# A change to a kernel

A Trainium2 kernel in Tile. Each change is traced through the code before it is run; then its result is given, and at the end why.

## The inputs

From the reference program:

~~~python
D_MODEL = 1024
BATCH = 1
SEQ = 256
DEPTH = 2
CHUNK = 64
QBLK = 128
A_HEADS = 4
A_DQK = 64
A_DV = 2 * A_DQK
B_HEADS = 4
B_DH = 128
C_HEADS = 4
C_DK = 128
C_DV = 256
ROPE_BASE = 10000.0
N_BRANCH = 3
D_FF = 2816
CONV_W = 3
LN_EPS = 1e-5
ALPHA = (2 * DEPTH) ** 0.25
BETA = (8 * DEPTH) ** -0.25
SPLITS = (A_HEADS * 2 * A_DQK, A_HEADS * 2 * A_DQK, A_HEADS * A_DV,
          B_HEADS * B_DH, B_HEADS * B_DH, B_HEADS * B_DH, B_HEADS,
          C_HEADS * C_DK, C_HEADS * C_DK, C_HEADS * C_DV, C_HEADS * C_DV,
          N_BRANCH * D_MODEL)
D_IN = int(sum(SPLITS))
SPLIT_IDX = tuple(int(v) for v in np.cumsum(SPLITS)[:-1])
N_MIXERS = 2
N_EVEN = (DEPTH + 1) // 2
N_ODD = DEPTH // 2
ALPHA_2 = (2.0 * DEPTH) ** 0.25
BETA_INIT = (8.0 * DEPTH) ** -0.25
GDN_K_HEADS = 4
GDN_V_HEADS = 8
GDN_HEAD_K = 128
GDN_HEAD_V = 128
GDN_KDIM = GDN_K_HEADS * GDN_HEAD_K
GDN_VDIM = GDN_V_HEADS * GDN_HEAD_V
GDN_CONV = 4
GDN_CHUNK = 64
GDN_QKV = 2 * GDN_KDIM + GDN_VDIM
def setup_inputs(seed=0):
    out = dict(first_inputs(seed))
    for name, value in second_inputs(seed + 1).items():
        if name != "x":
            out[name + "_2"] = value
    return out
def setup_inputs(seed=0):
    import zlib
    import numpy as np
    out = dict(_drawn_inputs(seed))
    spreads = {}
    factors = {'b_in': 4.112,
     'lam_q1': 43.81,
     'lam_k1': 5.207,
     'lam_q2': 8.0,
     'lam_k2': 5.32,
     'g_diff': 8.0,
     'g_ret': 8.0,
     'b_conv': 8.0,
     'a_norm_w_2': 18.332,
     'b_b_in_2': 5.057,
     'b_sinks_2': 8.0,
     'rel_bias_2': 3.052}
    for name, (base, spread) in spreads.items():
        noise = np.random.default_rng([zlib.crc32(name.encode()), seed]).standard_normal(out[name].shape)
        drawn = base * np.exp(spread * noise) if base else spread * noise
        out[name] = __import__('jax').numpy.asarray(drawn.astype(out[name].dtype))
    for name, factor in factors.items():
        out[name] = (out[name] * factor).astype(out[name].dtype)
    return out
~~~

## The kernel

This version passes the check below. Parts that the changes do not touch are left out, as marked.

~~~python
import math
from contextlib import ExitStack, contextmanager, nullcontext
import numpy as np
import concourse.bass as bass
from concourse import mybir
from concourse.masks import make_identity
F32 = mybir.dt.float32
F32R = mybir.dt.float32r
U32 = mybir.dt.uint32
I32 = mybir.dt.int32
AF = mybir.ActivationFunctionType
ALU = mybir.AluOpType
# ... lines 13 to 17 left out
class K:
    def __init__(self, ctx, tc, nraw=5, nhl=4, nunit=18):
# ... lines 20 to 29 left out
        self.const = ctx.enter_context(tc.tile_pool(name="const", bufs=1))
# ... lines 31 to 36 left out
        self.ones = self.const.tile([128, 128], F32, name="ones")
        nc.vector.memset(self.ones, 1.0)
# ... lines 39 to 92 left out
    def split(self, raw, k, n):
# ... lines 94 to 100 left out
        if self.fresh > 2:
            for q in range(0, k, k // 2):
                qs = slice(q, q + k // 2)
                self.nc.scalar.activation(hv[:, qs], raw[:, qs], AF.Copy)
                with self.pinned(self.pow if self.fresh == 3 and q else None):
                    self.nc.gpsimd.tensor_tensor(lv[:, qs], raw[:, qs], hv[:, qs].bitcast(F32), op=ALU.subtract)
        else:
            with self.pinned(self.markA if self.fresh else None):
                self.lastA = self.nc.scalar.activation(hv, raw, AF.Copy)
# ... lines 110 to 113 left out
    def hilo(self, hi, lo, src):
        self.hiA = self.nc.scalar.activation(hi, src, AF.Copy)
# ... lines 116 to 121 left out
    def transpose_tok(self, x, t, hi=None, lo=None, f32=None, nk=8):
        nc = self.nc
        for k0 in range(0, nk, 4):
# ... lines 125 to 130 left out
            if f32 is not None:
                nc.scalar.activation(f32[k0 // 4][:, :n, t * 128:(t + 1) * 128], pt[:, :n, :], AF.Copy)
    @contextmanager
    def after(self, marks):
        with self.pinned(marks[0]), self.pinned(marks[1]):
            yield
    def marks(self):
        return self.mark, self.markA
    def param(self, dst, src):
        if self.first_load is None:
            return self.nc.gpsimd.dma_start(dst, src)
        with self.pinned(self.first_load):
            return self.nc.sync.dma_start(dst, src)
    def pinned(self, ins):
        return self.tc.issue_after(ins.ins) if ins is not None else nullcontext()
    def scale_rows(self, rt, g, b):
        self.nc.vector.tensor_tensor(rt, rt, g, op=ALU.mult)
        self.nc.vector.tensor_tensor(rt, rt, b, op=ALU.add)
class Norm:
    def __init__(self, s, x, A, B, T=None, f32=None, mid=None):
        self.s, self.x, self.A, self.B, self.T, self.f32, self.mid = s, x, A, B, T, f32, mid
        self.st = [s.sm.tile([128, 2, 6], F32, tag="st", name="st") for _ in range(2)]
    def half(self, c, t):
        s, nc = self.s, self.s.nc
        nc.vector.bn_stats(self.st[t][:, c, :], self.x[:, t, c * 512:(c + 1) * 512])
        if c == 0:
            return
        mv = s.sm.tile([128, 2], F32, tag="mv", name="mv")
        nc.vector.bn_aggr(mv, self.st[t].rearrange("p a b -> p (a b)"))
        rs = s.sm.tile([128, 1], F32, tag="rs", name="rs")
        last = nc.vector.tensor_scalar_add(rs, mv[:, 1:2], EPS)
        s.pow = nc.gpsimd.tensor_tensor(rs, rs, s.nhalf[:, :1], op=ALU.pow)
        if t:
            with s.pinned(s.last_mm):
                self.transposes(0)
            self.affine(0)
            with s.pinned(last):
                self.low(0, 0)
            if self.mid:
                self.mid(self.f32)
        for h in range(2):
            xv = self.x[:, t, h * 512:(h + 1) * 512]
            last = nc.vector.tensor_scalar(xv, xv, mv[:, 0:1], rs, op0=ALU.subtract, op1=ALU.mult)
        if t:
            with s.pinned(last):
                self.low(0, 1)
            self.transposes(1)
            self.affine(1)
            for i in range(2):
                self.low(1, i)
    def transposes(self, t):
        s, nc = self.s, self.s.nc
        self.pt = []
        for k0 in (0, 4):
            pt = s.ps.tile([128, 4, 128], F32, tag="ms", name="pt", bufs=3)
            for j in range(4):
                nc.tensor.transpose(pt[:, j, :], self.x[:, t, (k0 + j) * 128:(k0 + j + 1) * 128], s.ident)
            self.pt.append(pt)
    def affine(self, t):
        s, nc, A, B = self.s, self.s.nc, self.A, self.B
        ts = slice(t * 128, (t + 1) * 128)
        self.h = []
        for i, pt in enumerate(self.pt):
            act = t == 0 or i == 1
            h = self.f32[i][:, :, ts] if self.f32 else s.act.tile([128, 4, 128], F32, tag="tmp", name="hT", bufs=4)
            for j in range(4):
                k = i * 4 + j
                if act:
                    s.markA = nc.scalar.activation(h[:, j, :], pt[:, j, :], AF.Identity, bias=B[:, k:k + 1], scale=A[:, k:k + 1])
                else:
                    s.markD = nc.vector.tensor_scalar(h[:, j, :], pt[:, j, :], A[:, k:k + 1], B[:, k:k + 1], op0=ALU.mult, op1=ALU.add)
            self.h.append(h)
            if self.T:
                hv = self.T[0][i][:, :, ts]
                if act:
                    s.markA = nc.scalar.activation(hv, h, AF.Copy)
                else:
                    nc.vector.tensor_copy(hv, h)
    def low(self, t, i):
        if self.T:
# ... lines 211 to 217 stand in the diff
    for ci, c in enumerate(chunks):
        ps = [s.ps.tile([128, 512], F32, tag="mm", name="gm", bufs=3) for _ in range(2)]
        wsrc = w(c)
        extra = rows(c) if rows is not None else None
        pieces = []
        for k0 in range(0, nk, 4):
            n = min(4, nk - k0)
            pieces.append((k0, n))
        tail = last_split if ci == len(chunks) - 1 else first_split if ci == 0 else 0
        main = pieces[:len(pieces) - tail]
        def mms(t, k0, n, wh, wl):
            for k in range(n):
                kk = k0 + k
                s.mm3(ps[t], xh[kk // 4][:, kk % 4, t * 128:(t + 1) * 128], xl[kk // 4][:, kk % 4, t * 128:(t + 1) * 128],
                      wh[:, k, :], wl[:, k, :], start=(kk == 0), stop=(kk == nk - 1))
        for k0, n in main:
            r = s.load(wsrc[:, k0:k0 + n, :], n, 512) if first is None else first
            first = None
            for q in range(0, n, 2):
                wh, wl = s.split(r[:, q:q + 2], 2, 512)
                for t in range(2):
                    mms(t, k0 + q, 2, wh, wl)
        tl = []
        for k0, n in pieces[len(pieces) - tail:]:
            r = s.load(wsrc[:, k0:k0 + n, :], n, 512)
            for q in range(0, n, 2):
                tl.append((k0 + q, 2) + s.split(r[:, q:q + 2], 2, 512))
        for t in range(2):
            for q in tl:
                mms(t, *q)
            evac(c, t, ps[t], extra)
        s.tick(2 if nk >= 8 else 1)
def gemm_T(s, xh, xl, wsrc, evac, ncol=256):
    nc = s.nc
    r = s.load(wsrc, 8, ncol)
    ps = s.ps.tile([128, 2, 256], F32, tag="mm", name="gt", bufs=3)
    for b in range(ncol // 128):
        wh, wl = s.split(r[:, :, b * 128:(b + 1) * 128], 8, 128)
        o = ps[:, b, :]
        for k in range(8):
            a = wh[:, k, :]
            nc.tensor.matmul(o, a, xh[k // 4][:, k % 4, :], start=(k == 0), stop=False)
            nc.tensor.matmul(o, a, xl[k // 4][:, k % 4, :], start=False, stop=False)
            nc.tensor.matmul(o, wl[:, k, :], xh[k // 4][:, k % 4, :], start=False, stop=(k == 7))
    evac(ps)
    s.tick()
class Block1:
    def __init__(self, s, a):
        self.s, self.a = s, a
        nc = s.nc
        A = s.act
        self.cst = A.tile([128, CW], F32, tag="cst", name="cst")
        o = 0
        def take(n):
            nonlocal o
            v = self.cst[:, o:o + n]
            o += n
            return v
        self.tri = take(256)
        self.maskB = take(256)
        self.Dm = take(1024).rearrange("p (h q) -> p h q", h=4)
        self.cos = take(128).rearrange("p (t d) -> p t d", t=2)
        self.sin = take(128).rearrange("p (t d) -> p t d", t=2)
        self.cT = A.tile([128, 8], F32, tag="cT", name="cT")
        nc.scalar.activation(self.cT, s.craw, AF.Silu)
        self.onesr = A.tile([128, 128], F32R, tag="onesr", name="onesr")
        nc.vector.tensor_copy(self.onesr, s.ones)
        self.bada = []
        for l in range(2):
            t = A.tile([128, 48], F32, tag="bada%d" % l, name="bada")
            nc.sync.dma_start(t, a["b_adaT"][l])
            self.bada.append(t)
        self.lnc = A.tile([128, 2, 2, 2, 8], F32, tag="lnc", name="lnc")
        nc.gpsimd.dma_start(self.lnc, a["lnc"])
        self.rowi = A.tile([1, 128], F32R, tag="rowi", name="rowi")
        self.keyi = A.tile([1, 64], F32R, tag="keyi", name="keyi")
        nc.vector.tensor_copy(self.rowi, self.maskrow())
        nc.vector.tensor_scalar(self.keyi, s.ones[0:1, :64], -1e30, None, op0=ALU.mult)
    def maskrow(self):
        nc, s = self.s.nc, self.s
        r = s.act.tile([1, 128], F32, tag="mr", name="mr")
        nc.gpsimd.memset(r[:, :64], 1.0)
        nc.gpsimd.memset(r[:, 64:], 0.0)
        return r
    def brow(self, src):
        t = self.s.act.tile([128, 512], F32, tag="brow", name="brow", bufs=2)
        self.s.param(t, src.to_broadcast([128, 512]))
        return t
    def ada_acc(self, l, j, h):
        s, nc, a = self.s, self.s.nc, self.a
        c = j * 2 + h
        acc = s.act.tile([128, 512], F32, tag="adac", name="adac", bufs=1)
        for p in range(2):
            r = s.load(a["w_ada"][l, c][:, p * 4:(p + 1) * 4, :], 4, 512)
            for k in range(4):
                kk = p * 4 + k
                if kk == 0:
                    nc.vector.tensor_scalar(acc, r[:, k, :], self.cT[:, kk:kk + 1], None, op0=ALU.mult)
                else:
                    nc.vector.scalar_tensor_tensor(acc, r[:, k, :], self.cT[:, kk:kk + 1], acc, op0=ALU.mult, op1=ALU.add)
        return acc
    def ada_first(self, j, h, col):
        s, nc, a = self.s, self.s.nc, self.a
        c = j * 2 + h
        acc = [s.act.tile([128, 512], F32, tag="tmp", name="adap", bufs=4) for _ in range(2)]
        pc = s.ps.tile([128, 4, 1], F32, tag="ms", name="pc", bufs=3)
# ... lines 324 to 341 stand in the diff
    def ada_split(self, acc):
        s, nc = self.s, self.s.nc
        t = s.unit([128, 2, 512], "adahl", F32R)
        nc.scalar.activation(t[:, 0, :], acc, AF.Copy)
        nc.gpsimd.tensor_tensor(t[:, 1, :], acc, t[:, 0, :].bitcast(F32), op=ALU.subtract)
        return t
    def ada_row(self, l, j, h, t, row):
        s, nc, a = self.s, self.s.nc, self.a
        c = j * 2 + h
        b = self.brow(a["b_ada"][l:l + 1, c * 512:(c + 1) * 512])
        pm = s.ps.tile([128, 512], F32, tag="ms", name="pm", bufs=3)
        nc.tensor.matmul(pm, self.onesr, t[:, 0, :], start=True, stop=False)
        nc.tensor.matmul(pm, self.onesr, t[:, 1, :], start=False, stop=True)
        nc.vector.tensor_tensor(row[:, h * 512:(h + 1) * 512], pm, b, op=ALU.add)
    def ada_col(self, l, j, h, t, col):
        s, nc = self.s, self.s.nc
        c = j * 2 + h
        pc = s.ps.tile([128, 4, 2], F32, tag="ms", name="pc", bufs=3)
        for q in range(4):
            qs = slice(q * 128, (q + 1) * 128)
            if len(t.shape) == 2:
                nc.tensor.matmul(pc[:, q, :], t[:, qs], s.ones[:, :2], start=True, stop=True)
            else:
                nc.tensor.matmul(pc[:, q, :], t[:, 0, qs], self.onesr[:, :2], start=True, stop=False)
                nc.tensor.matmul(pc[:, q, :], t[:, 1, qs], self.onesr[:, :2], start=False, stop=True)
        cv = col[:, h * 4:(h + 1) * 4]
        bv = self.bada[l][:, c * 4:(c + 1) * 4]
        if j in (1, 4):
            nc.vector.scalar_tensor_tensor(cv, pc[:, :, 0], 1.0, bv, op0=ALU.add, op1=ALU.add)
        else:
            nc.vector.tensor_tensor(cv, pc[:, :, 0], bv, op=ALU.add)
    def ada_tasks(self, l, j, dst):
        s, out, accs = self.s, [], {}
        fin = self.ada_row if j in (2, 5) else self.ada_col
        def acc(h):
            accs[h] = self.ada_split(self.ada_acc(l, j, h))
        for h in range(2):
            out.append((s.behind(lambda h=h: acc(h)), lambda h=h: fin(l, j, h, accs[h], dst)))
        return out
    def background(self, tasks, space):
        q = []
        rest = [lambda: None] * space
        for i, (f, g) in enumerate(tasks):
            q.append(f)
            q.extend(rest)
            if i:
                q.append(tasks[i - 1][1])
        q.append(tasks[-1][1])
        self.s.bg.extend(q)
    def col(self, name):
        return self.s.sm.tile([128, 8], F32, tag="col", name=name, bufs=12)
    def lncols(self, l, i):
        return self.lnc[:, l, i, 0, :], self.lnc[:, l, i, 1, :]
    def lnrows(self, l, i):
        s, a = self.s, self.a
        g = s.unit([128, 1024], "lng")
        b = s.unit([128, 1024], "lnb")
        s.nc.gpsimd.dma_start(g, a["ln_g"][l, i:i + 1, :].to_broadcast([128, 1024]))
        s.nc.gpsimd.dma_start(b, a["ln_b"][l, i:i + 1, :].to_broadcast([128, 1024]))
        return g, b
    def fuse(self, l, i, sc1, sh):
        nc = self.s.nc
        g, b = self.lncols(l, i)
        A, B = self.col("A"), self.col("B")
        nc.vector.tensor_tensor(B, b, sc1, op=ALU.mult)
        nc.vector.tensor_tensor(B, B, sh, op=ALU.add)
        nc.vector.tensor_tensor(A, g, sc1, op=ALU.mult)
        return A, B
    def lam(self, l):
        s, nc, a = self.s, self.s.nc, self.a
        lam_init = 0.8 - 0.6 * math.exp(-0.3 * l)
        v = s.sm.tile([128, 256], F32, tag="lamv", name="lamv", bufs=1)
        s.param(v, a["lam"][l:l + 1, :].to_broadcast([128, 256]))
        v = v.rearrange("p (m x d) -> p m x d", m=2, x=2)
        pr = s.sm.tile([128, 2, 64], F32, tag="lamp", name="lamp", bufs=1)
        with s.pinned(s.lastD):
            nc.vector.tensor_tensor(pr, v[:, :, 0, :], v[:, :, 1, :], op=ALU.mult)
        e = s.sm.tile([128, 2], F32, tag="lame", name="lame", bufs=1)
        nc.vector.reduce_sum(e, pr, axis=AX.X)
        with s.after((s.lastD, s.lastA)):
# ... lines 422 to 425 left out
    def mixer(self, l, xh, xl):
# ... lines 427 to 440 left out
        def evT(dst, base, scale=None):
            def f(i):
                def ev(ps):
                    for b in range(2):
                        j = 2 * i + b
                        o = dst[j // 4][:, j % 4, :]
                        if scale is not None and j < 4:
                            nc.scalar.activation(o, ps[:, b, :], AF.Identity, bias=bTq[:, j:j + 1], scale=scale)
# ... lines 449 to 534 left out
    def attn_a(self, aT, av, nl, gd):
# ... lines 536 to 538 left out
        for t in range(2):
            kw = 128 * (t + 1)
            po = s.ps.tile([128, 4, 128], F32, tag="ms", name="po", bufs=3)
            for hp in range(2):
                p, sm = [], []
                for m in range(2):
# ... lines 545 to 555 left out
                    for j in range(2):
                        nc.scalar.activation(pm[:, j, :kw], S[:, j, :kw], AF.Exp, bias=mx[:, j:j + 1], scale=sc, accum_out=su[:, j:j + 1])
# ... lines 558 to 576 left out
    def pv(self, p, t, v, out):
# ... lines 578 to 582 left out
        nc.scalar.activation(pT[:, :t + 1, :], pt[:, :t + 1, :], AF.Copy)
        for kt in range(t + 1):
            nc.tensor.matmul(out, pT[:, kt, :], v(kt), start=(kt == 0), stop=(kt == t))
    def forget(self, l, xh, xl):
# ... lines 587 to 604 left out
        for t in range(2):
            fp = s.ps.tile([128, 4], F32, tag="ms", name="fp", bufs=3)
            nc.tensor.matmul(fp, self.tri[:, :128], logf[:, t, :], start=True, stop=(t == 0))
            if t == 1:
                nc.tensor.matmul(fp, s.ones, logf[:, 0, :], start=False, stop=True)
            nc.vector.tensor_copy(Fq[:, t, :], fp)
        nlf = s.unit([128, 2, 4, 128], "nlf")
        for t in range(2):
            for h in range(4):
                nc.vector.tensor_scalar(nlf[:, t, h, :], s.ones, logf[:, t, h:h + 1], -1.0, op0=ALU.mult, op1=ALU.mult)
# ... lines 615 to 638 left out
    def ev_rot(self, cT):
        s, nc = self.s, self.s.nc
        def ev(c, t, ps, b):
# ... lines 642 to 658 left out
            nc.scalar.activation(cT[c - 2][:, :, t * 128:(t + 1) * 128], pt, AF.Copy)
# ... lines 660 to 688 left out
    def ffn(self, l, xh, xl):
# ... lines 690 to 694 left out
        for i in range(11):
# ... lines 696 to 700 left out
            for b in range(2):
                j = 2 * i + b
                nc.scalar.activation(cv[:, b, :], u[:, b, :], AF.Identity, bias=wc[:, j, 3:4], scale=wc[:, j, 2:3])
# ... lines 704 to 726 left out
    def run(self, x, nxt):
# ... lines 728 to 732 left out
        for h in range(2):
# ... lines 734 to 747 left out
            for k in range(4):
                kk = h * 4 + k
                pk_ = xp[kk // 2][:, kk % 2, :]
                if k % 2:
                    nc.scalar.activation(hs[:, k, :], pk_, AF.Identity, bias=sh[:, kk:kk + 1], scale=sc[:, kk:kk + 1])
# ... lines 753 to 781 left out
def small_T(s, xh, xl, wh, wl, n, bias):
# ... lines 783 to 792 left out
    else:
        nc.scalar.activation(zs, o, AF.Copy)
# ... lines 795 to 823 left out
class Block2:
# ... lines 825 to 888 left out
    def gdn(self, xh, xl):
# ... lines 890 to 897 left out
        def conv(i, dst):
            def ev(u):
                cv = s.act.tile([128, 2, 256], F32, tag="tmp", name="cvg", bufs=4)
                for b in range(2):
                    j = 2 * i + b
                    nc.scalar.activation(cv[:, b, :], u[:, b, :], AF.Copy, scale=wc[:, j, 3:4])
# ... lines 904 to 919 left out
        def norms(src):
# ... lines 921 to 928 left out
            nc.scalar.activation(sn, pn[:4, :], AF.Copy)
# ... lines 930 to 1024 left out
        for t in range(2):
            for g in range(2):
# ... lines 1027 to 1030 left out
                nc.scalar.activation(nw[t][:, gr[g], :], pw, AF.Copy)
            for g in range(2):
# ... lines 1033 to 1036 left out
                nc.scalar.activation(vn[t][:, gr[g], :], pu, AF.Copy)
# ... lines 1038 to 1043 left out
        def chunk(c):
# ... lines 1045 to 1059 left out
            if c < 3:
                for g in range(2):
# ... lines 1062 to 1067 left out
                    else:
                        nc.scalar.activation(sn[:, gr[g], :], pst, AF.Copy)
# ... lines 1070 to 1080 left out
        def outs(t):
            sq = s.sm.tile([128, 8], F32, tag="sqo", name="sqo")
            sqs.append(sq)
            for g in range(2):
# ... lines 1085 to 1089 left out
                if t == 0:
                    nc.scalar.activation(ov[:64], p2[:64], AF.Copy)
# ... lines 1092 to 1213 left out
    def inverse_merge(self, A, U):
# ... lines 1215 to 1220 left out
        for t in range(2):
# ... lines 1222 to 1224 left out
            for p in range(2):
# ... lines 1226 to 1228 left out
                nc.scalar.activation(Q[lo], pq[lo], AF.Copy)
            for p in range(2):
# ... lines 1231 to 1233 left out
                nc.scalar.activation(U[t][lo, :, 64 * p + 32:64 * p + 64], pu[lo], AF.Copy, scale=-1.0)
# ... lines 1235 to 1281 left out
    def swa(self, xh, xl, dr, fill):
# ... lines 1283 to 1299 left out
        def ev_q(i):
            def ev(ps):
                for b in range(2):
                    j = 2 * i + b
                    nc.scalar.activation(qT[j // 4][:, j % 4, :], ps[:, b, :], AF.Identity, bias=bq[:, j:j + 1], scale=0.125)
# ... lines 1305 to 1358 left out
    def turn(self, c):
# ... lines 1360 to 1362 left out
        for par in range(2):
# ... lines 1364 to 1368 left out
            nc.scalar.activation(pT[:, :t + 1], pt[:, :t + 1], AF.Copy)
# ... lines 1370 to 1438 left out
class Router:
# ... lines 1440 to 1463 left out
    def route(self):
        s, nc = self.s, self.s.nc
        lgT, lg, mx, mi, mf, w, s1, s2, sel, rk, gate = self.lgT, self.lg, self.mx, self.mi, self.mf, self.w, self.s1, self.s2, self.sel, self.rk, self.gate
        nc.scalar.activation(lgT, self.pl[:8, :], AF.Copy)
# ... lines 1468 to 1482 left out
        nc.tensor.matmul(rp[:, 1, :], s.ones, sel[:, 0, :], start=False, stop=True)
        nc.tensor.matmul(rp[:, 2, :], s.ones, sel[:, 0, :], start=True, stop=False)
        nc.tensor.matmul(rp[:, 2, :], s.ones, sel[:, 1, :], start=False, stop=True)
# ... lines 1486 to 1498 left out
def moe(s, x, xT, a, out, router):
    nc, tc = s.nc, s.tc
    E = 8
    acc = [s.unit([128, 1024], "acc") for _ in range(2)]
    for t in range(2):
        nc.gpsimd.memset(acc[t], 0.0)
# ... lines 1505 to 1508 left out
    def expert(e, base, ein=None):
# ... lines 1510 to 1527 left out
        nc.scalar.activation(PT, pt, AF.Copy)
# ... lines 1529 to 1564 left out
        for t in range(2):
            for h in range(2):
# ... lines 1567 to 1569 left out
                av = acc[t][:, h * 512:(h + 1) * 512]
# ... lines 1571 to 1586 left out
    for t in range(2):
        for h in range(2):
            hs = slice(h * 512, (h + 1) * 512)
            nc.vector.scalar_tensor_tensor(acc[t][:, hs], x[:, t, hs], ALPHA, acc[t][:, hs], op0=ALU.mult, op1=ALU.add)
        rt = acc[t]
# ... lines 1592 to 1699 left out
~~~

## The check

Each version is built for the chip and then run in the instruction-level simulator with its race detector on. The run must end, and the outputs must be finite and agree with the reference within bounds. A version can fail by a data race, a semaphore race, a deadlock, NaN or inf, wrong values, a read of memory that it has not written, or a refusal by the build. The simulator fills memory that was never written with NaN and refuses most reads of bytes that still belong to an earlier tile. Tile gives a tile its slot at its first write; tiles of one tag take their slots in the order in which the code first writes them, while other ready work may be reordered; a deadlock over slots is found when the kernel is built.

## Change 1, to the kernel above

~~~diff
--- before.py
+++ after.py
@@ -211,7 +211,7 @@
             ts = slice(t * 128, (t + 1) * 128)
             hv, lv = self.T[0][i][:, :, ts], self.T[1][i][:, :, ts]
             self.s.mark = self.s.nc.vector.tensor_tensor(lv, self.h[i], hv.bitcast(F32), op=ALU.subtract)
-PEK = ((1, 2, 3), (3,))
+PEK = ((), ())
 SQB = 128 ** -0.5
 def gemm_tok(s, xh, xl, w, nk, evac, chunks, rows=None, last_split=0, first=None, first_split=0):
     nc = s.nc
@@ -324,18 +324,22 @@
         def add(w, v, start=False, stop=False):
             for q in range(4):
                 nc.tensor.matmul(pc[:, q, :], w[:, q * 128:(q + 1) * 128], v, start=start and q == 0, stop=stop and q == 3)
+        n, started = 0, False
         for p in range(2):
             r = s.load(a["w_ada"][0, c][:, p * 4:(p + 1) * 4, :], 4, 512)
             for k in range(4):
                 ck = self.cT[:, p * 4 + k:p * 4 + k + 1]
-                if k == 0:
-                    nc.scalar.activation(acc[p], r[:, k, :], AF.Copy, scale=ck)
-                elif k in PEK[p]:
-                    add(r[:, k, :], ck, start=(p == 0 and k == PEK[0][0]))
+                if k in PEK[p]:
+                    add(r[:, k, :], ck, start=not started)
+                    started = True
+                    continue
+                if n < 2:
+                    nc.scalar.activation(acc[n], r[:, k, :], AF.Copy, scale=ck)
                 else:
-                    nc.vector.scalar_tensor_tensor(acc[k % 2], r[:, k, :], ck, acc[k % 2], op0=ALU.mult, op1=ALU.add)
+                    nc.vector.scalar_tensor_tensor(acc[n % 2], r[:, k, :], ck, acc[n % 2], op0=ALU.mult, op1=ALU.add)
+                n += 1
         nc.vector.tensor_tensor(acc[0], acc[0], acc[1], op=ALU.add)
-        add(acc[0], s.ones[:, :1], stop=True)
+        add(acc[0], s.ones[:, :1], start=not started, stop=True)
         cv = col[:, h * 4:(h + 1) * 4]
         bv = self.bada[0][:, c * 4:(c + 1) * 4]
         nc.vector.scalar_tensor_tensor(cv, pc[:, :, 0], 1.0 if j == 1 else 0.0, bv, op0=ALU.add, op1=ALU.add)
~~~

### Trace

1. The diff, hunk by hunk.
 - Hunk 1 sets `PEK` from `((1, 2, 3), (3,))` to `((), ())`. It is a Python constant and touches no memory by itself.
 - Hunk 2, head: adds the Python names `n, started = 0, False` in `ada_first`.
 - Hunk 2, loop: the branch order changes. A `k` in `PEK[p]` goes to TensorE into `pc` (PSUM, tag `ms`, bufs 3). Otherwise the first two products go to ScalarE into `acc[n]` (SBUF, tag `tmp`, bufs 4, `[128, 512]` F32), and later ones go to VectorE into `acc[n % 2]`.
 - Hunk 2, tail: the last `add` takes `start=not started`. No semaphore, pool or shape is altered.

2. The loop by hand. With both tuples empty, `if k in PEK[p]` is false for all eight trips, so `add` is never called inside the loop and `started` stays False.
 - First trips: p=0, k=0 has n=0, so `activation(acc[0], r[:, 0, :], AF.Copy, scale=ck)`. Then k=1 has n=1, so `activation(acc[1], r[:, 1, :], ...)`.
 - Middle: p=0, k=2 has n=2, so VectorE does acc[0] = r*ck + acc[0]. k=3 has n=3 and goes to acc[1].
 - Second half: p=1, k=0..3 have n=4..7 and go to acc[0], acc[1], acc[0], acc[1]. The last trip is n=7 into acc[1].

 `n += 1` stands after the if/else, so it runs on each of the eight trips.

3. Is any accumulator read before it is written? The first VectorE read of acc[0] is at n=2, after the ScalarE write at n=0. The first read of acc[1] is at n=3, after the write at n=1. Both writes cover `[128, 512]`, the full tile, from `r[:, k, :]`, which is 512 wide by `s.load(..., 4, 512)`. Hence no unwritten byte is read. The cross-engine order ScalarE to VectorE comes from the tile access history, as does each VectorE read-after-write on the same accumulator.

4. Is the sum still the same number? The wanted value per column is the sum over eight k and 128 partitions of w*c. In the old code products k=1,2,3 of p=0 and k=3 of p=1 were contracted on TensorE with `ck` as moving operand, and the other four were added in SBUF and contracted with ones. Now acc[0] holds k-chunks 0, 2, 4, 6 and acc[1] holds 1, 3, 5, 7. `tensor_tensor(acc[0], acc[0], acc[1], op=ALU.add)` joins them, and `add(acc[0], s.ones[:, :1], ...)` contracts over partitions. Each chunk counts once. `ck` indexes `p * 4 + k`, giving columns 0 to 7 of `cT`, which matches the loaded slices `p * 4:(p + 1) * 4`. All of it is fp32, so only rounding order differs.

5. The PSUM flags are the risky part: does `pc` get a proper group start now that the earlier `add` calls are gone? `started` is False, so `start=not started` is True, with `stop=True`. Inside `add`:
 - q=0: start True, writes `pc[:, 0, :]`.
 - q=1, 2, 3: start False, writing columns 1, 2, 3; q=3 also carries stop.

 The Trainium skill's PSUM page states that a first-flagged matmul clears the written-bits of the whole 2 KiB bank on the quadrants it writes, and that a matmul without the flag overwrites where the bit is clear. The output has 128 partitions, so all four quadrants are cleared at q=0. Columns 1 to 3 are then clear and each receives an overwrite, not an addition onto stale data. Each column receives exactly one matmul, so nothing later depends on a set bit.

6. Could the flag clear hurt another group in the same bank? `pc` is a PSUM tile, padded to one bank, and two live tiles never share one. The four matmuls are the only ones in that bank while `pc` lives, and TensorE's matmuls start and complete in program order per the Trainium skill's tensor page. So q=0 clears before q=1 writes.

7. Operand legality of the moved work.
 - ScalarE: `acc[1]` takes the same form of instruction as `acc[0]`, out and in in SBUF, scale a `[128, 1]` F32 pointer.
 - VectorE: `scalar_tensor_tensor` with two SBUF tensors, `r[:, k, :]` and the accumulator, plus a `[128, 1]` scalar. All span 128 partitions and start at partition 0, so the different-quadrant hang condition is not met. Output equals the second input exactly, element on element, with no offset overlap.
 - TensorE: stationary `acc[0][:, q*128:(q+1)*128]` is 128 by 128 F32, moving `ones[:, :1]` is F32, written by `nc.vector.memset(self.ones, 1.0)`. Output is one fp32 column.

8. Slots. Does the new first-write order cause a cycle? Tag `tmp`: acc[0] is first written at n=0 and acc[1] at n=1, in that order, and no other `tmp` tile is written between them within `ada_first`, before or after the change. The second write merely moves ahead of the p=1 load. Tag `ms`: `pc` is first written at the final `add` instead of at p=0, k=1, but no other `ms` tile is written inside `ada_first` in the printed lines, so its place in the sequence of `ms` tiles holds. It is held for a shorter time. What `s.load` does inside is left out.

9. Do the raw tiles get freed? Each `r` of four chunks is now read by ScalarE and VectorE only (p=0: two and two; p=1: four VectorE reads). None of these reads waits on this call's `pc`, so the raw slot no longer depends directly on a PSUM slot. For its slot, acc[1]'s write can wait only for an older `tmp` tile, whose readers stand earlier in the code. No wait loops back to a later instruction of this function. SBUF growth is zero.

10. Do neighbours lean on the removed matmuls? The evacuation `scalar_tensor_tensor(cv, pc[:, :, 0], ...)` reads the four columns, all written in the final `add`, and is ordered behind them by tile tracking. It has one PSUM tensor input; `bv` is in SBUF. The old `PEK[0][0]`, which would raise on an empty tuple, is deleted from the line that used it; `k in PEK[p]` on an empty tuple is legal. Whether left-out lines index `PEK` cannot be seen, and beside `k in PEK[p]` no printed line does.

11. Weighing. No printed line leads to a fault. The riskiest new access is the final four matmuls into `pc`, now the only writers of that bank; it is closed by `start=not started` together with `start=start and q == 0`, which clears the bank once and lets the other columns overwrite. The forecast is that this version should pass, slower on VectorE but with the right values. It computes the full result, so it is not a stub.

Verdict before the run: it passes the check (chance of passing: 95 in 100).

### Result

The version passed the check.

## Why change 1 passed

A near version read memory that it had not written, or went out of bounds:

~~~text
RuntimeError: Attempt to read data for sbuf tensor adap_119 (id: 30) accessed memory that's uninitialized
~~~

From that version to this one:

~~~diff
--- before.py
+++ after.py
@@ -325,16 +325,20 @@
             for q in range(4):
                 nc.tensor.matmul(pc[:, q, :], w[:, q * 128:(q + 1) * 128], v, start=start and q == 0, stop=stop and q == 3)
+        n, started = 0, False
         for p in range(2):
             r = s.load(a["w_ada"][0, c][:, p * 4:(p + 1) * 4, :], 4, 512)
             for k in range(4):
                 ck = self.cT[:, p * 4 + k:p * 4 + k + 1]
-                if k == 0:
-                    nc.scalar.activation(acc[p], r[:, k, :], AF.Copy, scale=ck)
-                elif k in PEK[p]:
-                    add(r[:, k, :], ck, start=(p == 0 and False))
+                if k in PEK[p]:
+                    add(r[:, k, :], ck, start=not started)
+                    started = True
+                    continue
+                if n < 2:
+                    nc.scalar.activation(acc[n], r[:, k, :], AF.Copy, scale=ck)
                 else:
-                    nc.vector.scalar_tensor_tensor(acc[k % 2], r[:, k, :], ck, acc[k % 2], op0=ALU.mult, op1=ALU.add)
+                    nc.vector.scalar_tensor_tensor(acc[n % 2], r[:, k, :], ck, acc[n % 2], op0=ALU.mult, op1=ALU.add)
+                n += 1
         nc.vector.tensor_tensor(acc[0], acc[0], acc[1], op=ALU.add)
-        add(acc[0], s.ones[:, :1], start=True, stop=True)
+        add(acc[0], s.ones[:, :1], start=not started, stop=True)
         cv = col[:, h * 4:(h + 1) * 4]
         bv = self.bada[0][:, c * 4:(c + 1) * 4]
~~~

The place most likely to break is the first write of `acc[1]`. With `PEK = ((), ())` all eight products stay in SBUF, so both accumulators are needed from the second product on. `if n < 2:` with `acc[n]` makes products 0 and 1 plain ScalarE writes, and `n % 2` first accumulates at n=2 and n=3, after those writes.

The near version kept `if k == 0:` with `acc[p]`. At p=0, k=1 it ran `scalar_tensor_tensor(acc[k % 2], ...)`, reading `acc[1]`, whose first plain write comes only at p=1, k=0. The message names a tile called `adap`, the name of both accumulators; `acc[1]` is likely the one. Had the read been allowed, the p=1, k=0 write would also have erased products 1 and 3 (not run).

In the kernel before the change, `(1, 2, 3)` sent those products to TensorE, so nothing touched `acc[1]` before p=1, k=0. The rule, that an accumulator is written before it is read, comes from the code and the message.

The other risk, the lone PSUM group, is closed by `start=not started`: q=0 clears the bank's bits and columns 1 to 3 overwrite, as the Trainium skill's PSUM page states.

On a chip. No chip run of this version is shown, and a pass in the simulator leaves that open.

The trace in hindsight. Steps 2 and 3 decided it: the counts n=0 to 7 and both first writes before the reads at n=2 and n=3 recount correctly. Step 5 rightly closed the PSUM start.

Step 10 is false in "which would raise on an empty tuple": with both tuples empty, `k in PEK[p]` is never true, so the old `PEK[0][0]` was never evaluated. The real danger of the old branches was `acc[k % 2]` read ahead of `acc[p]`, which the trace did not name as the reason for the counter.

Step 8 noted `s.load` as left out, and step 10 noted unseen uses of `PEK`; the pass settles both for the simulator. "slower on VectorE" in step 11 is not run.

To carry over. When a change moves which products an accumulator pair receives, list the first operation on each accumulator in loop order and check that it is a plain write under the new selection, including the case where the diverted set is empty.
